# A change to a kernel

A Trainium2 kernel in Tile. Each change is traced through the code before it is run; then its result is given, and at the end why.

## The inputs

From the reference program:

~~~python
D_MODEL = 2048
BATCH = 1
SEQ = 256
DEPTH = 2
HEAD_DIM = 128
GRID_W = 64
QBLK = 128
A_QBLK = 64
EPS = 1e-6
N_HEADS_TOTAL = D_MODEL // HEAD_DIM
A_HEADS = N_HEADS_TOTAL // 2
A_PATTERNS = ((128, 1), (512, 4), (2048, 16))
B_HEADS = N_HEADS_TOTAL - A_HEADS
NA_ROWS_MAX = 8
NA_COLS = 16
C_HEADS = N_HEADS_TOTAL // 2
C_KV_HEADS = C_HEADS // 4
C_WINDOW = 128
D_HEADS = N_HEADS_TOTAL - C_HEADS
D_KV_HEADS = D_HEADS // 4
ROPE_THETA = 10000.0
A_W = A_HEADS * HEAD_DIM
B_W = B_HEADS * HEAD_DIM
C_W = C_HEADS * HEAD_DIM
C_KV_W = C_KV_HEADS * HEAD_DIM
D_W = D_HEADS * HEAD_DIM
D_KV_W = D_KV_HEADS * HEAD_DIM
EVEN_SPLITS = (A_W, A_W, A_W, A_W, B_W, B_W, B_W, B_W)
ODD_SPLITS = (C_W, C_KV_W, C_KV_W, C_W, D_W, D_KV_W, D_KV_W, D_W)
EVEN_IN = sum(EVEN_SPLITS)
ODD_IN = sum(ODD_SPLITS)
EVEN_MIX = A_W + B_W
ODD_MIX = C_W + D_W
kernel_name = 'hybrid_dilated_neighbourhood_sink_axial_encoder'
_drawn_inputs = setup_inputs
def setup_inputs(seed: int = 0) -> dict:
    key = jax.random.key(seed)
    ks = jax.random.split(key, 12)
    n_even = (DEPTH + 1) // 2
    n_odd = DEPTH // 2
    nrm = jax.random.normal
    f32 = jnp.float32
    return {
        'x': nrm(ks[0], (BATCH, SEQ, D_MODEL), f32),
        'norm_g': 1.0 + 0.02 * nrm(ks[1], (DEPTH, D_MODEL), f32),
        'final_g': 1.0 + 0.02 * nrm(ks[2], (D_MODEL,), f32),
        'w_in_even': nrm(ks[3], (n_even, D_MODEL, EVEN_IN), f32) * D_MODEL ** -0.5,
        'w_out_even': nrm(ks[4], (n_even, EVEN_MIX, D_MODEL), f32) * EVEN_MIX ** -0.5,
        'rpb_b': 0.1 * nrm(ks[5], (n_even, B_HEADS, 2 * NA_ROWS_MAX - 1, 2 * NA_COLS - 1), f32),
        'w_in_odd': nrm(ks[6], (n_odd, D_MODEL, ODD_IN), f32) * D_MODEL ** -0.5,
        'w_out_odd': nrm(ks[7], (n_odd, ODD_MIX, D_MODEL), f32) * ODD_MIX ** -0.5,
        'sinks_c': 0.5 * nrm(ks[8], (n_odd, C_HEADS), f32),
        'qnorm_d': 1.0 + 0.02 * nrm(ks[9], (n_odd, HEAD_DIM), f32),
        'knorm_d': 1.0 + 0.02 * nrm(ks[10], (n_odd, HEAD_DIM), f32),
    }
def setup_inputs(seed=0):
    import zlib
    import numpy as np
    out = dict(_drawn_inputs(seed))
    spreads = {}
    factors = {'norm_g': 7.981,
     'final_g': 2.772,
     'rpb_b': 7.297,
     'sinks_c': 8.0,
     'qnorm_d': 8.0,
     'knorm_d': 8.0}
    for name, (base, spread) in spreads.items():
        noise = np.random.default_rng([zlib.crc32(name.encode()), seed]).standard_normal(out[name].shape)
        drawn = base * np.exp(spread * noise) if base else spread * noise
        out[name] = __import__('jax').numpy.asarray(drawn.astype(out[name].dtype))
    for name, factor in factors.items():
        out[name] = (out[name] * factor).astype(out[name].dtype)
    return out
~~~

## The kernel

This version passes the check below.

~~~python
from contextlib import ExitStack
import numpy as np
import concourse.bass as bass
import concourse.tile as tile
from concourse import mybir
from concourse.masks import make_identity
from concourse._compat import with_exitstack
F32 = mybir.dt.float32
F32R = mybir.dt.float32r
BF16 = mybir.dt.bfloat16
I32 = mybir.dt.int32
U16 = mybir.dt.uint16
AF = mybir.ActivationFunctionType
ALU = mybir.AluOpType
AX = mybir.AxisListType
P = 128
D = 2048
S = 256
HD = 128
KC = D // P
KK = 2
NJ = KC // KK
NN = D // 512
EPS = 1e-6
SCALE = HD ** -0.5
BIG = 1e30
GRID_W = 64
WARM = 15
AHEAD = 2
RPB_R, RPB_C = 15, 31
@with_exitstack
def encoder(ctx, tc, a, out):
    nc = tc.nc
    pool = lambda name, bufs, **kw: ctx.enter_context(tc.tile_pool(name=name, bufs=bufs, **kw))
    const = pool("const", 1)
    big = pool("big", 1)
    wp = pool("wp", 5)
    hp = pool("hp", 3)
    pp = pool("pp", 2)
    tp = pool("tp", 2)
    sm = pool("sm", 4)
    PS = bass.MemoryType.PSUM
    dram = pool("dram", 1, space=bass.MemoryType.DRAM)
    ps_mm = pool("ps_mm", 2, space=PS)
    ps_at = pool("ps_at", 3, space=PS)
    ps_o = pool("ps_o", 1, space=PS)
    class Weights:
        def __init__(self, src, hi=None, lo=None, x=None):
            raw = wp.tile([P, 1024], F32, tag="wraw", name="wraw")
            self.hi = hi or hp.tile([P, 1024], F32R, tag="whi", name="whi")
            self.lo = lo or hp.tile([P, 1024], F32R, tag="wlo", name="wlo")
            cuts = KK if x in (0, 1) else 1
            cols = [slice(i * 1024 // cuts, (i + 1) * 1024 // cuts) for i in range(cuts)]
            if isinstance(src, list):
                for place, piece in src:
                    nc.sync.dma_start(place(raw), piece)
            for i, c in enumerate(cols):
                load = nc.sync.dma_start if x is None else pinned
                if not isinstance(src, list):
                    load(raw[:, c], src[:, c])
                if x is not None and i == 0:
                    pinned(xraw[x], a["xt"][x].rearrange("p (k t) -> p k t", k=KK))
            for i, c in enumerate(cols):
                nc.scalar.copy(self.hi[:, c], raw[:, c])
                nc.vector.tensor_sub(self.lo[:, c], raw[:, c], self.hi[:, c].bitcast(F32))
                if x is not None:
                    for m in (i,) if cuts > 1 else range(KK):
                        k = x * KK + m
                        split(xh[k], xl[k], xraw[x][:, m, :], gcol[:, k : k + 1])
    def side_by_side(left, right):
        for j in range(NJ):
            pieces = []
            for i, group in enumerate((left, right)):
                place = lambda raw, i=i: raw.rearrange("p (k c) -> p k c", k=KK)[:, :, i * S : (i + 1) * S]
                src = group[j // 2].rearrange("p (k c) -> p k c", c=S)
                pieces.append((place, src[:, j % 2 * KK : (j % 2 + 1) * KK]))
            plan.append((pieces, None))
    pin = tc.keep_in_program_order
    plan, ready = [], []
    def weights(ahead=AHEAD):
        while plan and len(ready) <= ahead:
            src, x = plan.pop(0)
            ready.append(Weights(src, x=x))
        return ready.pop(0)
    def pinned(dst, src, **kw):
        tc.keep_in_program_order(nc.sync.dma_start(dst, src, **kw))
    def split(hi, lo, src, scale=None, kept=lambda x: x):
        if scale is None:
            kept(nc.scalar.copy(hi, src))
            nc.vector.tensor_sub(lo, src, hi.bitcast(F32))
        else:
            kept(nc.scalar.mul(hi, src, scale))
            nc.vector.scalar_tensor_tensor(
                out=lo, in0=src, scalar=scale, in1=hi.bitcast(F32), op0=ALU.mult, op1=ALU.subtract
            )
    def mm3(dst, lh, ll, rh, rl, first, last):
        nc.tensor.matmul(dst, lh, rh, start=first, stop=False, skip_group_check=True)
        nc.tensor.matmul(dst, lh, rl, start=False, stop=False, skip_group_check=True)
        nc.tensor.matmul(dst, ll, rh, start=False, stop=last, skip_group_check=True)
    X = [big.tile([P, 4, 2, S], F32R, tag=f"x{k}", name=f"x{k}") for k in range(KC // 4)]
    xx = [X[k // 4][:, k % 4].rearrange("p c t -> p (c t)") for k in range(KC)]
    xh = [X[k // 4][:, k % 4, 0, :] for k in range(KC)]
    xl = [X[k // 4][:, k % 4, 1, :] for k in range(KC)]
    h = [big.tile([P, 2, 512], F32, tag=f"h{n}", name=f"h{n}") for n in range(NN)]
    xraw = [big.tile([P, KK, S], F32, tag=f"mh{j}", name="xraw") for j in range(NJ)]
    gcol = const.tile([P, 2 * KC], F32, tag="gcol", name="gcol")
    nc.scalar.dma_start(gcol, a["norm_g"])
    warm = const.tile([P, 1], F32, tag="warm", name="warm")
    nc.vector.memset(warm, 0.0)
    nc.scalar.activation(warm, warm, AF.Exp)
    idle = tp.tile([P, S], F32R, tag="pth", name="idle", bufs=1)
    nc.vector.memset(idle.bitcast(F32), 0.0)
    ps_idle = ps_o.tile([P, S], F32, tag="o", name="ps_idle")
    for _ in range(WARM):
        nc.tensor.matmul(ps_idle, idle[:, :P], idle, start=True, stop=True, skip_group_check=True)
    ident = const.tile([P, P], F32, tag="ident", name="ident")
    ones = const.tile([P, P], F32, tag="ones", name="ones")
    cosT = const.tile([P, 2, P], F32, tag="cosT", name="cosT")
    sinT = const.tile([P, 2, P], F32, tag="sinT", name="sinT")
    maskB = const.tile([P, S], F32, tag="maskB", name="maskB")
    nsink = const.tile([P, 8], F32, tag="nsink", name="nsink")
    gq = const.tile([P, P], F32, tag="gq", name="gq")
    gk = const.tile([P, P], F32, tag="gk", name="gk")
    def load_h(n):
        x = a["x"].rearrange("(t p) d -> p t d", p=P)
        pinned(h[n], x[:, :, n * 512 : (n + 1) * 512])
    NR = 8 * RPB_R * RPB_C
    rows = dram.tile([GRID_W, NR], F32, tag="rows", name="rows")
    def load_consts():
        pinned(rows, a["rpb_b"].rearrange("h r c -> (h r c)").partition_broadcast(GRID_W))
        pinned(maskB, a["mask_b"])
        pinned(cosT, a["cos"])
        pinned(sinT, a["sin"])
        pinned(gq, a["qnorm_d"].partition_broadcast(P))
        pinned(gk, a["knorm_d"].partition_broadcast(P))
        sink = sm.tile([P, 8], F32, tag="sink", name="sink", bufs=1)
        pinned(sink, a["sinks_c"].partition_broadcast(P))
        nc.gpsimd.tensor_scalar_mul(nsink, sink, -1.0)
    def rsqrt(dst, ss, n, mean):
        x = sm.tile([P, n], F32, tag="rs_x", name="rs_x")
        nc.vector.tensor_scalar(x, ss, mean, EPS, ALU.mult, ALU.add)
        y = sm.tile([P, n], I32, tag="rs_y", name="rs_y")
        nc.vector.tensor_scalar(y, x.bitcast(I32), -0.5, 1597463007.0, ALU.mult, ALU.add)
        y = y.bitcast(F32)
        for it in range(3):
            t = sm.tile([P, n], F32, tag="rs_t", name="rs_t")
            nc.vector.tensor_mul(t, y, y)
            nc.vector.scalar_tensor_tensor(t, t, -0.5, x, ALU.mult, ALU.mult)
            z = dst if it == 2 else sm.tile([P, n], F32, tag="rs_z", name="rs_z")
            nc.vector.scalar_tensor_tensor(z, t, 1.5, y, ALU.add, ALU.mult)
            y = z
    def square_sums(parts, n, t=None):
        for tt in range(2) if t is None else (t,):
            junk = tp.tile([P, 512], BF16, tag="junk", name="junk", bufs=1)
            tc.keep_in_program_order(
                nc.scalar.activation(junk, h[n][:, tt, :], AF.Square, accum_out=parts[:, tt, n : n + 1])
            )
    def row_scale(layer, parts):
        ss = sm.tile([P, 2], F32, tag="ss", name="ss")
        nc.vector.tensor_reduce(ss, parts, AX.X, ALU.add)
        r = const.tile([P, 2], F32, tag=f"rstd{layer}", name=f"rstd{layer}")
        rsqrt(r, ss, 2, 1.0 / D)
        half, minus = [const.tile([P, 2], F32, tag=f"{x}{layer}", name=f"{x}{layer}") for x in ("half", "minus")]
        nc.vector.tensor_scalar_mul(half, r, 0.5)
        nc.vector.tensor_scalar_mul(minus, r, -SCALE)
        return r, half, minus
    def spread_scale(r):
        bc = ps_at.tile([P, S], F32, tag="at", name="ps_bc")
        for tt in range(2):
            t = tp.tile([P, P], F32, tag="rb", name="rb")
            nc.vector.tensor_scalar_mul(t, ones, r[:, tt : tt + 1])
            nc.tensor.transpose(bc[:, tt * P : (tt + 1) * P], t, ident)
        rq = const.tile([P, S], F32, tag="rq", name="rq")
        nc.vector.tensor_scalar_mul(rq, bc, -SCALE)
        return rq
    evac, post, later, bg, held, done, gated = [], [], [], [], [], set(), {}
    live = {"q": 0, "k": 0, "silu": 0, "bias": 0}
    ROOM = {"q": 2, "k": 2, "silu": 3, "bias": 4}
    def advance(queue):
        while queue:
            try:
                next(queue[0])
                return True
            except StopIteration:
                queue.pop(0)
        return False
    def step():
        advance(evac)
        advance(post)
        turn(later)
        turn(jobs)
        attention()
        turning()
    def attention():
        i = 0
        while i < len(bg):
            try:
                beside = next(bg[i])
            except StopIteration:
                bg.pop(i)
                continue
            if not beside:
                return True
            i += 1
        return i > 0
    def drain():
        while evac or post or later or jobs or bg:
            step()
        while turns:
            turning()
    turns = []
    def turning():
        for i, t in enumerate(list(turns)):
            if i and steps[id(turns[i - 1])] < 3:
                break
            steps[id(t)] += 1
            next(t)
        if turns and steps[id(turns[0])] == 6:
            turns.pop(0)
    steps, jobs = {}, []
    def turn(queue):
        for i, job in enumerate(list(queue)):
            if i and steps[id(queue[i - 1])] < 3 or i > 1:
                break
            steps[id(job)] += 1
            try:
                next(job)
            except StopIteration:
                steps[id(job)] = 99
        while queue and steps[id(queue[0])] == 99:
            steps.pop(id(queue.pop(0)))
    def need(pr):
        while pr not in done:
            assert evac or post or later or jobs or bg
            step()
    def take(tag):
        while live[tag] == ROOM[tag]:
            assert attention(), tag
        live[tag] += 1
    def room(tag):
        while live[tag] == ROOM[tag]:
            yield
    def by_feature():
        acc = ps_mm.tile([P, 2, 512], F32, tag="mm", name="ps_f")
        for j in range(KC // 4):
            w = weights()
            for i in range(4):
                k = 4 * j + i
                cols = [slice(i * S + f * P, i * S + (f + 1) * P) for f in range(2)]
                for f, c in enumerate(cols):
                    nc.tensor.matmul(
                        acc[:, f, :], w.hi[:, c], xx[k], start=k == 0, stop=False, skip_group_check=True
                    )
                for f, c in enumerate(cols):
                    nc.tensor.matmul(
                        acc[:, f, :S], w.lo[:, c], xh[k], start=False, stop=k == KC - 1, skip_group_check=True
                    )
            step()
        return acc
    def by_token(width, acc, fg=None):
        n = 1024 // width
        for j in range(KC // n):
            if fg:
                fg(j)
            w = weights()
            for i in range(n):
                k, c = j * n + i, slice(i * width, (i + 1) * width)
                for t in range(2):
                    m = slice(t * P, (t + 1) * P)
                    mm3(acc[t][:, :width], xh[k][:, m], xl[k][:, m], w.hi[:, c], w.lo[:, c], k == 0, k == KC - 1)
            step()
        return acc
    def token_acc():
        acc = ps_mm.tile([P, 2, 512], F32, tag="mm", name="ps_t")
        return [acc[:, t, :] for t in range(2)]
    def pair(tag):
        take(tag)
        return [pp.tile([P, 2, S], F32R, tag=tag + c, name=tag + c, bufs=ROOM[tag]) for c in "hl"]
    def silu_tile():
        take("silu")
        return pp.tile([P, 2, S], F32, tag="silu", name="silu", bufs=ROOM["silu"])
    def values_tile():
        return [pp.tile([P, 2, 512], F32R, tag="v" + c, name="v" + c, bufs=1) for c in "hl"]
    def scaled(acc, rbc):
        f = tp.tile([P, 2, S], F32, tag="tmp", name="qf", bufs=4)
        nc.scalar.copy(f, acc[:, :, S:])
        nc.vector.tensor_add(f, acc[:, :, :S], f)
        nc.vector.tensor_mul(f, f, rbc.unsqueeze(1).to_broadcast([P, 2, S]))
        return f
    def scaled_split(tag, acc, rbc):
        dst = pair(tag)
        split(*dst, scaled(acc, rbc))
        return dst
    def values(dst, acc, r):
        hi, lo = dst
        for t in range(2):
            split(hi[:, t, :], lo[:, t, :], acc[t], r[:, t : t + 1])
    def evict_gates(acc, half, pairs):
        for i, pr in enumerate(pairs):
            g = tp.tile([P, 2, S], F32, tag="tmp", name="gf", bufs=4)
            for t in range(2):
                nc.scalar.mul(g[:, t, :], acc[t][:, i * S : (i + 1) * S], half[:, t : t + 1])
            later.append(gate(g, pr))
            steps[id(later[-1])] = 0
            yield
    def gate(g, pr):
        e = tp.tile([P, 2, S], F32, tag="ge", name="ge")
        tc.keep_in_program_order(nc.scalar.activation(e, g, AF.Tanh))
        nc.vector.scalar_tensor_tensor(g, e, 1.0, g, ALU.add, ALU.mult)
        yield
        halves = tp.tile([P, 2, 2, S], U16, tag="ge", name="gh")
        tc.keep_in_program_order(
            nc.gpsimd.tensor_copy(halves, g.bitcast(U16).rearrange("p t (k s) -> p t s k", s=2))
        )
        yield
        across = g.rearrange("p t k -> p (t k)").bitcast(U16).rearrange("p (s c q) -> p s c q", s=2, c=2)
        for t in range(2):
            pinned(
                across[:, :, :, t * P : (t + 1) * P].rearrange("p s c q -> p (s c) q"),
                halves[:, t].rearrange("p s k -> p (s k)"), transpose=True,
            )
        yield
        yield
        yield
        yield from room("silu")
        s = silu_tile()
        tc.keep_in_program_order(
            nc.gpsimd.tensor_copy(s.bitcast(U16).rearrange("p c (q s) -> p s c q", s=2), across)
        )
        yield
        gated[pr] = s
        yield
    def evict_turned(acc, parts):
        for i, (tag, scale, give) in enumerate(parts):
            f = tp.tile([P, 2, S], F32, tag="tmp", name="tf", bufs=4)
            for t in range(2):
                nc.scalar.mul(f[:, t, :], acc[t][:, i * S : (i + 1) * S], scale[:, t : t + 1])
            jobs.append(turned(f, tag, give))
            steps[id(jobs[-1])] = 0
            yield
    def turned(f, tag, give):
        words = tp.tile([P, 2, S], F32, tag="tmp2", name="tw")
        halves, across = [
            x.rearrange("p t k -> p (t k)").bitcast(U16).rearrange("p (x y z) -> p x y z", x=2, y=2) for x in (words, f)
        ]
        pin(nc.gpsimd.tensor_copy(halves, f.bitcast(U16).rearrange("p t (k s) -> p t s k", s=2)))
        yield
        for t in range(2):
            pinned(
                across[:, :, :, t * P : (t + 1) * P].rearrange("p s c q -> p (s c) q"),
                halves[:, t].rearrange("p s k -> p (s k)"), transpose=True,
            )
        yield
        yield
        yield
        pin(nc.gpsimd.tensor_copy(words.bitcast(U16).rearrange("p c (q s) -> p s c q", s=2), across))
        yield
        yield from room(tag)
        dst = pair(tag)
        split(*dst, words, None, pin)
        yield
        give(dst)
        yield
    def heads_by_token(acc, r):
        q = tp.tile([P, 2, 2, P], F32, tag="tmp", name="rq", bufs=4)
        for t in range(2):
            nc.scalar.mul(q[:, t].rearrange("p a d -> p (a d)"), acc[t], r[:, t : t + 1])
        ss = sm.tile([P, 4], F32, tag="dss", name="dss")
        for i in range(4):
            junk = tp.tile([P, 512], BF16, tag="junk", name="junk", bufs=1)
            nc.scalar.activation(junk[:, :P], q[:, i // 2, i % 2, :], AF.Square, accum_out=ss[:, i : i + 1])
        return q, ss
    def normed_rope(tag, q, ss, g, scale, give, begin):
        rr = sm.tile([P, 4], F32, tag="drr", name="drr")
        rsqrt(rr, ss, 4, 1.0 / HD)
        for i in range(4):
            s = q[:, i // 2, i % 2, :]
            nc.vector.scalar_tensor_tensor(s, s, rr[:, i : i + 1], g, ALU.mult, ALU.mult)
        yield
        u = tp.tile([P, 2, 2, P], F32, tag="tmp2", name="ru")
        w = tp.tile([P, 2, 2, P], F32, tag="tmp2", name="rw")
        for t in range(2):
            if t:
                yield
            nc.vector.tensor_mul(u[:, t], q[:, t], cosT[:, t, :].unsqueeze(1).to_broadcast([P, 2, P]))
            for part in range(2):
                v = lambda x, p: x.rearrange("p a (h c i) -> p a h c i", h=2, c=2)[:, :, :, p, :]
                sn = sinT[:, t, :].rearrange("p (h c i) -> p h c i", h=2, c=2)[:, :, part, :]
                nc.vector.tensor_mul(
                    v(w[:, t], part), v(q[:, t], 1 - part), sn.unsqueeze(1).to_broadcast([P, 2, 2, 32])
                )
        nc.vector.tensor_add(u, u, w)
        yield
        yield
        yield
        yield from room(tag)
        tr = ps_at.tile([P, 2, S], F32, tag="at", name="ps_tr")
        for t in range(2):
            for hh in range(2):
                nc.tensor.transpose(tr[:, hh, t * P : (t + 1) * P], u[:, t, hh, :], ident)
        dst = pair(tag)
        split(*dst, tr, scale)
        give(dst)
        yield
        yield
        begin()
    mh = [big.tile([P, 2, S], F32R, tag=f"mh{i}", name=f"mh{i}") for i in range(8)]
    ml = [big.tile([P, 2, S], F32R, tag=f"ml{i}", name=f"ml{i}") for i in range(8)]
    def bias_table(src):
        take("bias")
        b = pp.tile([P, 2, S], F32, tag="bias", name="bias", bufs=ROOM["bias"])
        pinned(b, src)
        return b
    def bias_rpb(head):
        raw = tp.tile([P, 2, S], F32, tag="rpb", name="rpb", bufs=1)
        for half in range(2):
            for qt in range(2):
                r = 2 * qt + half
                at = head * RPB_R * RPB_C + (7 - r) * RPB_C + 15
                src = bass.AP(
                    rows.tensor, rows.offset + at, [[NR - 1, GRID_W], [RPB_C, 4], [1, GRID_W]]
                )
                pinned(
                    raw[half * GRID_W : (half + 1) * GRID_W, qt, :].rearrange("p (r c) -> p r c", r=4), src
                )
        take("bias")
        b = pp.tile([P, 2, S], F32, tag="bias", name="bias", bufs=ROOM["bias"])
        nc.gpsimd.tensor_tensor(b, maskB.unsqueeze(1).to_broadcast([P, 2, S]), raw, op=ALU.subtract)
        return b
    def attend(idx, q, kv, frees, bias=None, sink=None, shared=False):
        (qh, ql), (kh, kl) = q, kv[0]
        kvh = lambda i: kv[2] if shared else i
        W = S + 1 if sink is not None else S
        st = {}
        def logits(i):
            s = ps_at.tile([P, 2, S], F32, tag="at", name="ps_s")
            n = kvh(i)
            for t in range(2):
                c = slice(t * P, (t + 1) * P)
                mm3(s[:, t, :], qh[:, i, c], ql[:, i, c], kh[:, n, :], kl[:, n, :], True, True)
            mn = sm.tile([P, 2], F32, tag="mn", name="mn")
            if bias is None:
                nc.vector.tensor_reduce(mn, s, AX.X, ALU.min)
                st[i] = s, mn
                return
            t_ = tp.tile([P, 2, S + 8], F32, tag="lg", name="lg")
            if sink is not None:
                c = nsink[:, sink[i] : sink[i] + 1]
                nc.gpsimd.tensor_copy(t_[:, :, S : S + 1], c.unsqueeze(1).to_broadcast([P, 2, 1]))
            for t in range(2):
                nc.vector.tensor_tensor_reduce(
                    t_[:, t, :S], s[:, t, :], bias[i][:, t, :], 1.0,
                    3e38 if sink is None else nsink[:, sink[i] : sink[i] + 1],
                    ALU.add, ALU.min, mn[:, t : t + 1],
                )
            st[i] = t_, mn
        def free(which):
            for tag in filter(which, frees):
                live[tag] -= 1
        def probs(i):
            lg, mn = st[i]
            p = tp.tile([P, 2, S + 8], F32, tag="pr", name="pr")
            den = sm.tile([P, 2], F32, tag="den", name="den")
            for t in range(2):
                nc.scalar.activation(
                    p[:, t, :W], lg[:, t, :W], AF.Exp, bias=mn[:, t : t + 1], scale=-1.0,
                    accum_out=den[:, t : t + 1],
                )
            rd = sm.tile([P, 2], F32, tag="rden", name="rden")
            nc.vector.reciprocal(rd, den)
            for t in range(2):
                if shared:
                    nc.scalar.mul(p[:, t, :S], p[:, t, :S], rd[:, t : t + 1])
                else:
                    nc.vector.tensor_scalar_mul(p[:, t, :S], p[:, t, :S], rd[:, t : t + 1])
            st[i] = p
        def turned(i):
            halves = tp.tile([P, 2, 2, S], U16, tag="lg", name="ph")
            across = tp.tile([P, 2, 2, S], U16, tag="pr", name="pa")
            words = st[i][:, :, :S].bitcast(U16).rearrange("p t (k s) -> p t s k", s=2)
            nc.gpsimd.tensor_copy(halves, words)
            for t in range(2):
                pinned(
                    across[:, :, :, t * P : (t + 1) * P].rearrange("p s c q -> p (s c) q"),
                    halves[:, t].rearrange("p s k -> p (s k)"), transpose=True,
                )
            st[i] = across
        def joined(i):
            words = tp.tile([P, 2, S], F32, tag="lg", name="pt")
            nc.gpsimd.tensor_copy(words.bitcast(U16).rearrange("p c (q s) -> p s c q", s=2), st[i])
            st[i] = words
        def parted(i):
            if i == 0:
                st["p"] = [tp.tile([P, 2, 2, S], F32R, tag="pt" + c, name="pt" + c, bufs=1) for c in "hl"]
            hi, lo = [x[:, :, i, :] for x in st["p"]]
            tc.keep_in_program_order(nc.scalar.copy(hi, st[i]))
            nc.vector.tensor_sub(lo, st[i], hi.bitcast(F32))
        def weigh(heads, o):
            hi, lo = st["p"]
            vh, vl, v0 = kv[1]()
            c = slice(v0 + kvh(heads.start) * P, v0 + kvh(heads.start) * P + P)
            for k in range(2):
                mm3(o[:, heads, :], vh[:, k, c], vl[:, k, c], hi[:, k, heads, :], lo[:, k, heads, :], k == 0, k == 1)
        logits(0)
        yield
        logits(1)
        free(lambda tag: tag != "silu")
        yield
        probs(0)
        yield
        turned(0)
        probs(1)
        yield
        turned(1)
        yield
        joined(0)
        yield
        joined(1)
        parted(0)
        yield
        parted(1)
        yield
        while held or kv[1]() is None:
            yield
        held.append(idx)
        o = ps_o.tile([P, 2, S], F32, tag="o", name="ps_out")
        if not shared:
            weigh(slice(0, 1), o)
        yield True
        weigh(slice(0, 2) if shared else slice(1, 2), o)
        yield True
        while idx not in gated:
            yield True
        m = tp.tile([P, 2, S], F32, tag="tmp", name="mx", bufs=4)
        pin(nc.vector.tensor_mul(m, o, gated.pop(idx)))
        split(mh[idx], ml[idx], m)
        free(lambda tag: tag == "silu")
        done.add(idx)
        yield True
        held.clear()
    def product_out(acc, c, pr, t, first, last, cols=slice(0, 512)):
        for hh in range(2):
            k, n = slice(t * P, (t + 1) * P), slice(hh * 512 + cols.start, hh * 512 + cols.stop)
            mm3(
                acc[:, cols], mh[pr][:, hh, k], ml[pr][:, hh, k], c.hi[:, n], c.lo[:, n],
                first and hh == 0, last and hh == 1,
            )
    def out_accs(kind, n):
        if kind == "even" or n < NN - 1:
            return token_acc()
        return [ps_at.tile([P, 512], F32, tag="at", name="ps_t") for _ in range(2)]
    def add_h(n, t, acc):
        nc.vector.tensor_add(h[n][:, t, :], acc, h[n][:, t, :])
    ORDER = {"even": list(range(8)), "odd": [4, 5, 6, 7, 0, 1, 2, 3]}
    def out_order(kind):
        order = ORDER[kind]
        seq = [(n, pr) for n in range(2) for pr in order[:6]]
        seq += [(n, pr) for pr in order[6:] for n in range(2)] + [(2, pr) for pr in order]
        return seq + [(3, pr) for pr in (order if kind == "even" else order[:4])]
    def out_plan(kind):
        plan.extend((a["w_out_" + kind][n][pr], None) for n, pr in out_order(kind))
    EVEN = ["v 0 g 1", "g 0 v 1", "g 0 v 1", "0 1 v g"]
    for u in range(4):
        for kind in EVEN[u].split():
            if kind == "v":
                plan.extend((a["even_t"][u][j], None if u else j) for j in range(8))
            elif kind == "g":
                side_by_side(a["even_f"][2 * u][2], a["even_f"][2 * u + 1][2])
            else:
                side_by_side(*(a["even_f"][2 * u + int(kind)][i] for i in range(2)))
    out_plan("even")
    for t, fs in ((0, ()), (1, (10, 11)), (2, (12, 13))):
        plan.extend((a["odd_t"][t][j], None) for j in range(8))
        if fs:
            side_by_side(*(a["odd_f"][f] for f in fs))
    for fs in ((0, 1), (2,), (6, 7), (3,), (4,), (8, 9), (5,)):
        if len(fs) == 2:
            side_by_side(*(a["odd_f"][f] for f in fs))
        else:
            plan.extend((a["odd_f"][fs[0]][j], None) for j in range(4))
    out_plan("odd")
    parts0 = sm.tile([P, 2, NN], F32, tag="parts", name="parts")
    scales = {}
    def opening(j):
        if j == 2:
            make_identity(nc, ident)
            nc.gpsimd.memset(ones, 1.0)
        if j > 3:
            load_h(j - 4)
        if j == 7:
            square_sums(parts0, 0)
    def first_scale():
        for n in range(1, NN):
            square_sums(parts0, n)
            yield
        scales[0] = row_scale(0, parts0)
        yield
    v = {}
    def evict_even(u, kind, acc):
        r, half, minus = scales[0]
        if kind == "v":
            tiles = values_tile()
            values(tiles, acc, r)
            yield
            yield
            v[u] = tiles
        elif kind == "g":
            yield from evict_gates(acc, half, (2 * u, 2 * u + 1))
        else:
            p, st = 2 * u + int(kind), {}
            heads = (2 * (p % 4), 2 * (p % 4) + 1)
            bias = [bias_table(a["bias_a"][x]) if p < 4 else bias_rpb(x) for x in heads]
            def begin(dst):
                bg.append(attend(p, st["q"], (dst, lambda: u in v and (*v[u], p % 2 * S) or None), ("q", "k", "silu", "bias", "bias"), bias))
            yield from evict_turned(acc, [("q", minus, lambda dst: st.__setitem__("q", dst)), ("k", r, begin)])
        yield
    def later_consts():
        load_consts()
        yield
    for u in range(4):
        if u == 1:
            bg.append(later_consts())
        for kind in EVEN[u].split():
            if u or kind != "v":
                acc = by_token(512, token_acc())
            else:
                acc = [ps_at.tile([P, 512], F32, tag="at", name="ps_t") for _ in range(2)]
                by_token(512, acc, opening)
                evac.append(first_scale())
            evac.append(evict_even(u, kind, acc))
    def project_out(kind, complete, beside=lambda n, i: None):
        accs, order, count = {}, ORDER[kind], [0] * NN
        for n, pr in out_order(kind):
            if n not in accs:
                need(pr)
                accs[n] = out_accs(kind, n)
            need(pr)
            c = weights()
            for t in range(2):
                product_out(accs[n][t], c, pr, t, pr == order[0], pr == order[-1])
            step()
            beside(n, count[n])
            count[n] += 1
            if count[n] == len(order):
                for t in range(2):
                    add_h(n, t, accs[n][t])
                complete(n)
        drain()
        return accs
    parts1 = sm.tile([P, 2, NN], F32, tag="parts", name="parts")
    def turned_input(n, c):
        halves = tp.tile([P, 2, 2, S], U16, tag="tmp2", name="hh")
        across = tp.tile([P, 2, 2, S], U16, tag="pr", name="ha")
        cols = h[n][:, :, c * S : (c + 1) * S].bitcast(U16)
        nc.gpsimd.tensor_copy(halves, cols.rearrange("p t (k s) -> p t s k", s=2))
        yield
        for t in range(2):
            pinned(
                across[:, :, :, t * P : (t + 1) * P].rearrange("p s c q -> p (s c) q"),
                halves[:, t].rearrange("p s k -> p (s k)"), transpose=True,
            )
        yield
        yield
        words = tp.tile([P, 2, S], F32, tag="rpb", name="hw", bufs=1)
        nc.gpsimd.tensor_copy(words.bitcast(U16).rearrange("p c (q s) -> p s c q", s=2), across)
        yield
        for i in range(2):
            k = 4 * n + 2 * c + i
            split(xh[k], xl[k], words[:, i, :], gcol[:, KC + k : KC + k + 1], tc.keep_in_program_order)
        yield
        yield
    def next_input(n):
        if n < NN - 1:
            for c in range(2):
                turns.append(turned_input(n, c))
                steps[id(turns[-1])] = 0
            square_sums(parts1, n)
            return
        for c in range(2):
            tr = ps_at.tile([P, 2, S], F32, tag="at", name="ps_ht")
            for i in range(2):
                for t in range(2):
                    nc.tensor.transpose(
                        tr[:, i, t * P : (t + 1) * P],
                        h[n][:, t, (2 * c + i) * P : (2 * c + i + 1) * P], ident,
                    )
            for i in range(2):
                k = 4 * n + 2 * c + i
                split(xh[k], xl[k], tr[:, i, :], gcol[:, KC + k : KC + k + 1])
        square_sums(parts1, n)
    def second_scale():
        for _ in range(4):
            yield
        scales[1] = spread_scale(r1)
        yield
    project_out("even", next_input)
    r1, half1, _ = row_scale(1, parts1)
    evac.append(second_scale())
    v = values_tile()
    def part(acc, i):
        return [x[:, i * S : (i + 1) * S] for x in acc]
    def attend_odd(branch, i, st):
        frees = ["q", "silu"] + ["bias", "bias"] * (branch == 0) + ["k"] * (i == 3)
        kv, heads = (st["k"], lambda: (*v, (1 - branch) * S), i // 2), (2 * i, 2 * i + 1)
        bg.append(
            attend(4 * branch + i, st["q", i], kv, frees, st.get(("bias", i)), heads if branch == 0 else None, True)
        )
    def evict_values(acc, branch):
        c = (1 - branch) * S
        values([x[:, :, c : c + S] for x in v], acc, r1)
        yield
    def evict_heads(st, which, acc):
        for i, key in enumerate(which):
            if key is not None:
                q, ss = heads_by_token(part(acc, i), r1)
                g, scale = (gk, 1.0) if key == "k" else (gq, -SCALE)
                give = lambda dst, key=key: st.__setitem__(key, dst)
                begin = (lambda: None) if key == "k" else lambda key=key: attend_odd(1, key[1], st)
                post.append(normed_rope("k" if key == "k" else "q", q, ss, g, scale, give, begin))
            yield
    def evict_odd(i, acc, st):
        st["q", i] = scaled_split("q", acc, scales[1])
        st["bias", i] = [bias_table(a["bias_c"][x]) for x in (2 * i, 2 * i + 1)]
        yield
        yield
        while "k" not in st:
            yield
        attend_odd(0, i, st)
        yield
    def gate_pairs(first):
        evac.append(evict_gates(by_token(512, token_acc()), half1, (first, first + 1)))
    st = {}
    acc = by_token(512, token_acc())
    evac += [evict_heads(st, ("k", None), acc), evict_values(part(acc, 1), 1)]
    for i in (0, 2):
        evac.append(evict_heads(st, (("q", i), ("q", i + 1)), by_token(512, token_acc())))
        gate_pairs(4 + i)
    st = {}
    acc = by_token(512, token_acc())
    evac += [evict_turned(acc, [("k", r1, lambda dst: st.__setitem__("k", dst))]), evict_values(part(acc, 1), 0)]
    for i in range(4):
        evac.append(evict_odd(i, by_feature(), st))
        if i % 2 == 0:
            gate_pairs(i)
    gfin, final = [], []
    parts2 = sm.tile([P, 2, NN], F32, tag="parts", name="parts")
    late = ORDER["odd"][4:]
    def beside(n, i):
        if (n, i) == (2, 0):
            for m in range(NN):
                gfin.append(pp.tile([P, 512], F32, tag="bias", name="gfin", bufs=4))
                nc.sync.dma_start(gfin[m], a["final_g"][m * 512 : (m + 1) * 512].partition_broadcast(P))
        if n == 2 and i % 2:
            j = i // 2
            room = X[j].rearrange("p k c t -> p (k c t)")
            final.append(Weights(a["w_out_odd"][NN - 1][late[j]], room[:, :1024], room[:, 1024:]))
        if (n, i) in ((2, 4), (2, 6), (3, 1)):
            m = i // 2 - 2 if n == 2 else 2
            for t in range(2):
                nc.vector.tensor_mul(h[m][:, t, :], h[m][:, t, :], gfin[m])
    accs = project_out("odd", lambda n: square_sums(parts2, n), beside)[NN - 1]
    full, halves = slice(0, 512), [slice(0, 256), slice(256, 512)]
    sums = sm.tile([P, 2], F32, tag="sums", name="sums", bufs=1)
    nc.vector.tensor_reduce(sums, parts2[:, :, : NN - 1], AX.X, ALU.add)
    nc.vector.tensor_scalar(sums, sums, 1.0 / D, EPS, ALU.mult, ALU.add)
    minus = sm.tile([P, 2], F32, tag="minus", name="minus", bufs=1)
    nc.vector.tensor_scalar_mul(minus, sums, -0.5)
    nc.scalar.activation(warm, sums[:, :1], AF.Sqrt)
    col = lambda name: sm.tile([P, 1], F32, tag="rc_" + name, name="rc_" + name)
    y3 = lambda t, c: h[NN - 1][:, t, c]
    def add_y3(t, c, acc):
        pin(nc.vector.tensor_add(y3(t, c), acc, y3(t, c)))
    def added(t, c, acc, others=None):
        ss = col("ss")
        add_y3(t, c, acc)
        junk = tp.tile([P, 512], BF16, tag="junk", name="junk", bufs=1)
        if others is None:
            pin(nc.scalar.activation(junk[:, c], y3(t, c), AF.Square, accum_out=ss))
        else:
            y = y3(t, c)
            pin(nc.vector.tensor_tensor_reduce(junk[:, c], y, y, 1.0, others, ALU.mult, ALU.add, ss))
        return ss
    def scale_of(ss, t):
        root, y, half, u, r = [col(name) for name in ("root", "y", "half", "u", "r")]
        pin(nc.scalar.activation(root, ss, AF.Sqrt, bias=sums[:, t : t + 1], scale=1.0 / D))
        pin(nc.vector.tensor_scalar(half, ss, -0.5 / D, minus[:, t : t + 1], ALU.mult, ALU.add))
        pin(nc.vector.reciprocal(y, root))
        pin(nc.vector.tensor_scalar(u, y, y, half, ALU.mult, ALU.mult))
        pin(nc.vector.tensor_scalar(r, u, 1.5, y, ALU.add, ALU.mult))
        return r
    def finish(n, t, r, cols=full, scalar=False):
        y = h[n][:, t, cols]
        if n == NN - 1:
            pin(nc.vector.scalar_tensor_tensor(y, y, r, gfin[n][:, cols], ALU.mult, ALU.mult))
        elif scalar:
            pin(nc.scalar.mul(y, y, r))
        else:
            pin(nc.vector.tensor_scalar_mul(y, y, r))
        pin(nc.sync.dma_start(out[t * P : (t + 1) * P, n * 512 + cols.start : n * 512 + cols.stop], y))
    for j, pr in enumerate(late):
        product_out(accs[0], final[j], pr, 0, False, j == 3)
    r = scale_of(added(0, full, accs[0]), 0)
    finish(0, 0, r)
    finish(2, 0, r, scalar=True)
    finish(1, 0, r)
    finish(3, 0, r)
    for j, pr in enumerate(late[:3]):
        product_out(accs[1], final[j], pr, 1, False, j == 2)
    add_y3(1, full, accs[1])
    ends = [ps_at.tile([P, 512], F32, tag="at", name="ps_e"), ps_o.tile([P, 512], F32, tag="o", name="ps_e")]
    ss = None
    for c, z in zip(halves, ends):
        product_out(z, final[3], late[3], 1, True, True, c)
        ss = added(1, c, z[:, c], ss)
    r = scale_of(ss, 1)
    finish(0, 1, r, halves[0])
    finish(0, 1, r, halves[1])
    finish(1, 1, r, scalar=True)
    finish(2, 1, r, scalar=True)
    finish(3, 1, r)
def _constants():
    f = np.float32
    t = np.arange(S)
    d = np.abs(t[:, None] - t[None, :])
    slope = (2.0 ** (-8.0 * np.arange(1, 9, dtype=f) / 8)).astype(f)
    count = sum(((d <= w // 2 // g * g) & (d % g == 0)).astype(f) for w, g in ((128, 1), (512, 4), (2048, 16)))
    log = np.where(count > 0, np.log(np.maximum(count, 1)), f(-BIG)).astype(f)
    dist = slope[:, None, None] * d.astype(f)
    def rows(x):
        n = x.shape[0]
        return np.ascontiguousarray(x.reshape(n, 2, P, S).transpose(0, 2, 1, 3))
    bias_a = rows((dist - log).astype(f))
    bias_c = rows(np.where(d <= 128, dist, f(BIG)).astype(f))
    c = np.arange(GRID_W)
    lo = np.clip(c - 8, 0, GRID_W - 16)
    ok = (c[None, :] >= lo[:, None]) & (c[None, :] < lo[:, None] + 16)
    mask_b = np.tile(np.where(ok, f(0), f(BIG)), (2, 4)).astype(f)
    inv = (f(10000.0) ** (-np.arange(32, dtype=f) / f(32))).astype(f)
    def tab(fn, sign):
        cols = []
        for pos in (t // GRID_W, t % GRID_W):
            v = fn((pos.astype(f)[:, None] * inv[None, :]).astype(f)).astype(f)
            cols += [sign * v, v]
        x = np.concatenate(cols, axis=1).astype(f)
        return np.ascontiguousarray(x.reshape(2, P, P).transpose(1, 0, 2))
    return {"bias_a": bias_a, "bias_c": bias_c, "mask_b": mask_b, "cos": tab(np.cos, f(1)), "sin": tab(np.sin, f(-1))}
def _laid_out(i):
    c = np.ascontiguousarray
    w = i["w_in_even"][0].reshape(D, 2, 4, 4, 256)
    f = np.concatenate([w[:, :, :2], w[:, :, 3:]], axis=2).reshape(4, 4, P, 2, 3, 4, 256)
    even_f = c(f.transpose(3, 5, 4, 0, 2, 1, 6)).reshape(8, 3, 4, P, 1024)
    t = w[:, :, 2].reshape(8, 2, P, 4, 512)
    even_t = c(t.transpose(3, 0, 2, 1, 4)).reshape(4, 8, P, 1024)
    w = i["w_in_odd"][0].reshape(D, 20, 256)
    f = np.concatenate([w[:, 4:6], w[:, :4], w[:, 6:10], w[:, 16:]], axis=1).reshape(4, 4, P, 14, 256)
    odd_f = c(f.transpose(3, 0, 2, 1, 4)).reshape(14, 4, P, 1024)
    t = np.concatenate([w[:, 14:16], w[:, 10:14]], axis=1).reshape(8, 2, P, 3, 512)
    odd_t = c(t.transpose(3, 0, 2, 1, 4)).reshape(3, 8, P, 1024)
    def rows(w):
        return c(w.reshape(8, 2, P, NN, 512).transpose(3, 0, 2, 1, 4)).reshape(NN, 8, P, 1024)
    x = i["x"][0]
    return {
        "x": c(x),
        "xt": c(x.T.reshape(NJ, KK, P, S).transpose(0, 2, 1, 3)).reshape(NJ, P, KK * S),
        "norm_g": c(i["norm_g"].reshape(2, KC, P).transpose(2, 0, 1)).reshape(P, 2 * KC),
        "final_g": c(i["final_g"]),
        "even_f": even_f,
        "even_t": even_t,
        "w_out_even": rows(i["w_out_even"][0]),
        "rpb_b": c(i["rpb_b"][0]),
        "odd_f": odd_f,
        "odd_t": odd_t,
        "w_out_odd": rows(i["w_out_odd"][0]),
        "sinks_c": c(i["sinks_c"][0]),
        "qnorm_d": c(i["qnorm_d"][0]),
        "knorm_d": c(i["knorm_d"][0]),
    }
def kernel(**inputs):
    import concourse.bacc as bacc
    from concourse.bass_utils import run_bass_kernel_spmd
    nc = bacc.Bacc("TRN2", target_bir_lowering=False, num_devices=1)
    arrays, args = {}, {}
    for name, v in {**_laid_out({k: np.asarray(v) for k, v in inputs.items()}), **_constants()}.items():
        arrays[f"in_{name}"] = v
        args[name] = nc.dram_tensor(f"in_{name}", v.shape, mybir.dt.from_np(v.dtype), kind="ExternalInput").ap()
    out = nc.dram_tensor("out_0", (S, D), F32, kind="ExternalOutput").ap()
    with tile.TileContext(nc) as tc:
        encoder(tc, args, out)
    r = run_bass_kernel_spmd(nc, [arrays], core_ids=[0])
    return r.results[0]["out_0"].reshape(1, S, D)
~~~

## The check

Each version is built for the chip and then run in the instruction-level simulator with its race detector on. The run must end, and the outputs must be finite and agree with the reference within bounds. A version can fail by a data race, a semaphore race, a deadlock, NaN or inf, wrong values, a read of memory that it has not written, or a refusal by the build. The simulator fills memory that was never written with NaN and refuses most reads of bytes that still belong to an earlier tile. Tile gives a tile its slot at its first write; tiles of one tag take their slots in the order in which the code first writes them, while other ready work may be reordered; a deadlock over slots is found when the kernel is built.

## Change 1, to the kernel above

~~~diff
--- before.py
+++ after.py
@@ -125,17 +125,25 @@
         x = a["x"].rearrange("(t p) d -> p t d", p=P)
         pinned(h[n], x[:, :, n * 512 : (n + 1) * 512])
     NR = 8 * RPB_R * RPB_C
+    RUN = 5 * RPB_C + GRID_W
     rows = dram.tile([GRID_W, NR], F32, tag="rows", name="rows")
     def load_consts():
-        pinned(rows, a["rpb_b"].rearrange("h r c -> (h r c)").partition_broadcast(GRID_W))
-        pinned(maskB, a["mask_b"])
-        pinned(cosT, a["cos"])
-        pinned(sinT, a["sin"])
-        pinned(gq, a["qnorm_d"].partition_broadcast(P))
-        pinned(gk, a["knorm_d"].partition_broadcast(P))
         sink = sm.tile([P, 8], F32, tag="sink", name="sink", bufs=1)
-        pinned(sink, a["sinks_c"].partition_broadcast(P))
-        nc.gpsimd.tensor_scalar_mul(nsink, sink, -1.0)
+        for dst, src in (
+            (rows, a["rpb_b"].rearrange("h r c -> (h r c)").partition_broadcast(GRID_W)),
+            (maskB, a["mask_b"]),
+            (cosT, a["cos"]),
+            (sinT, a["sin"]),
+            (gq, a["qnorm_d"].partition_broadcast(P)),
+            (gk, a["knorm_d"].partition_broadcast(P)),
+            (sink, a["sinks_c"].partition_broadcast(P)),
+        ):
+            pinned(dst, src)
+            yield
+            yield
+        yield
+        pin(nc.gpsimd.tensor_scalar_mul(nsink, sink, -1.0))
+        yield
     def rsqrt(dst, ss, n, mean):
         x = sm.tile([P, n], F32, tag="rs_x", name="rs_x")
         nc.vector.tensor_scalar(x, ss, mean, EPS, ALU.mult, ALU.add)
@@ -173,7 +181,7 @@
         rq = const.tile([P, S], F32, tag="rq", name="rq")
         nc.vector.tensor_scalar_mul(rq, bc, -SCALE)
         return rq
-    evac, post, later, bg, held, done, gated = [], [], [], [], [], set(), {}
+    evac, post, later, prep, once, bg, held, done, gated = [], [], [], [], [], [], [], set(), {}
     live = {"q": 0, "k": 0, "silu": 0, "bias": 0}
     ROOM = {"q": 2, "k": 2, "silu": 3, "bias": 4}
     def advance(queue):
@@ -187,6 +195,8 @@
     def step():
         advance(evac)
         advance(post)
+        advance(prep)
+        advance(once)
         turn(later)
         turn(jobs)
         attention()
@@ -204,7 +214,7 @@
             i += 1
         return i > 0
     def drain():
-        while evac or post or later or jobs or bg:
+        while evac or post or prep or later or jobs or bg:
             step()
         while turns:
             turning()
@@ -231,7 +241,7 @@
             steps.pop(id(queue.pop(0)))
     def need(pr):
         while pr not in done:
-            assert evac or post or later or jobs or bg
+            assert evac or post or prep or later or jobs or bg
             step()
     def take(tag):
         while live[tag] == ROOM[tag]:
@@ -411,22 +421,32 @@
         b = pp.tile([P, 2, S], F32, tag="bias", name="bias", bufs=ROOM["bias"])
         pinned(b, src)
         return b
-    def bias_rpb(head):
+    def tables(src, keep):
+        for s in src:
+            yield from room("bias")
+            keep.append(bias_table(s))
+            yield
+    def neighbourhoods(first, keep):
         raw = tp.tile([P, 2, S], F32, tag="rpb", name="rpb", bufs=1)
         for half in range(2):
+            at = first * RPB_R * RPB_C + (5 - half) * RPB_C + 15
+            run = bass.AP(rows.tensor, rows.offset + at, [[NR - 1, GRID_W], [RPB_R * RPB_C, 2], [1, RUN]])
+            pinned(raw[half * GRID_W : (half + 1) * GRID_W, :, :RUN], run)
+            yield
+        yield
+        for i in range(2):
+            yield from room("bias")
+            take("bias")
+            b = pp.tile([P, 2, S], F32, tag="bias", name="bias", bufs=ROOM["bias"])
             for qt in range(2):
-                r = 2 * qt + half
-                at = head * RPB_R * RPB_C + (7 - r) * RPB_C + 15
-                src = bass.AP(
-                    rows.tensor, rows.offset + at, [[NR - 1, GRID_W], [RPB_C, 4], [1, GRID_W]]
-                )
-                pinned(
-                    raw[half * GRID_W : (half + 1) * GRID_W, qt, :].rearrange("p (r c) -> p r c", r=4), src
-                )
-        take("bias")
-        b = pp.tile([P, 2, S], F32, tag="bias", name="bias", bufs=ROOM["bias"])
-        nc.gpsimd.tensor_tensor(b, maskB.unsqueeze(1).to_broadcast([P, 2, S]), raw, op=ALU.subtract)
-        return b
+                w = raw[:, i, 2 * (1 - qt) * RPB_C :]
+                window = bass.AP(w.tensor, w.offset, [list(w.ap[0]), [RPB_C, 4], [1, GRID_W]])
+                pin(nc.gpsimd.tensor_tensor(
+                    b[:, qt, :].rearrange("p (r c) -> p r c", r=4), maskB.rearrange("p (r c) -> p r c", r=4), window,
+                    op=ALU.subtract,
+                ))
+            keep.append(b)
+            yield
     def attend(idx, q, kv, frees, bias=None, sink=None, shared=False):
         (qh, ql), (kh, kl) = q, kv[0]
         kvh = lambda i: kv[2] if shared else i
@@ -501,6 +521,8 @@
             c = slice(v0 + kvh(heads.start) * P, v0 + kvh(heads.start) * P + P)
             for k in range(2):
                 mm3(o[:, heads, :], vh[:, k, c], vl[:, k, c], hi[:, k, heads, :], lo[:, k, heads, :], k == 0, k == 1)
+        while bias is not None and len(bias) < 2:
+            yield
         logits(0)
         yield
         logits(1)
@@ -609,17 +631,15 @@
         else:
             p, st = 2 * u + int(kind), {}
             heads = (2 * (p % 4), 2 * (p % 4) + 1)
-            bias = [bias_table(a["bias_a"][x]) if p < 4 else bias_rpb(x) for x in heads]
+            bias = []
+            prep.append(tables([a["bias_a"][x] for x in heads], bias) if p < 4 else neighbourhoods(heads[0], bias))
             def begin(dst):
                 bg.append(attend(p, st["q"], (dst, lambda: u in v and (*v[u], p % 2 * S) or None), ("q", "k", "silu", "bias", "bias"), bias))
             yield from evict_turned(acc, [("q", minus, lambda dst: st.__setitem__("q", dst)), ("k", r, begin)])
         yield
-    def later_consts():
-        load_consts()
-        yield
     for u in range(4):
         if u == 1:
-            bg.append(later_consts())
+            once.append(load_consts())
         for kind in EVEN[u].split():
             if u or kind != "v":
                 acc = by_token(512, token_acc())
~~~

### Trace

1. Hunks in order.
- `RUN = 5 * RPB_C + GRID_W` = 219. `load_consts` becomes a generator: seven pinned loads, two yields after each, then a pinned `nsink` multiply.
- New queues `prep` and `once`. `step()` advances both, while `drain` and `need` test only `prep`.
- `bias_rpb` is replaced by the generator `neighbourhoods` (tags `rpb` with 1 slot, `bias` with 4). `tables` wraps `bias_table`.
- `attend` waits while `len(bias) < 2`. `evict_even` starts with `bias = []` and queues a generator. `later_consts` goes, and `once.append(load_consts())` comes at u == 1.

2. Source addresses. The old load put column `head*465 + (7-r)*31 + 15 - p + 31*r' + c` of row p into `raw[half*64+p, qt, r'*64+c]`, with r = 2qt + half. The new `run` puts column `first*465 + (5-half)*31 + 15 + 465*i + j - p` at `raw[half*64+p, i, j]`. The window starts at j = `2*(1-qt)*31` and adds 31r' + c. For qt=0 the row is 5-half+2 = 7-half, and r = half, so they are equal. For qt=1 the row is 5-half, and r = 2+half gives 7-2-half, again equal. The head is first+i, which matches `heads`. The addressing is the same as before.

3. Bounds. The largest window index is 62 + 93 + 63 = 218, inside the 219 written. Columns 219..255 are never written and never read. The lowest DRAM column is first=0, half=1, p=63: 4*31+15-63 = 76. The highest is first=6, half=0, i=1, j=218, p=0: 2790+155+15+465+218 = 3643, below NR = 3720. No row is left, so no unwritten byte is touched. Both halves together cover 128 partitions.

4. Shapes and operand rules. Destination `raw[64 partitions, 2, :219]` meets source 64 x 2 x 219. In the subtract, output and mask are `[128, 4, 64]`, and the window is `[list(w.ap[0]), [31, 4], [1, 64]]`. Could the overlapping window be illegal? It is a read, and dim 0 keeps the tile's own partition step. The Trainium skill's SBUF page takes partitions from dim 0 and treats later dims as element steps along the partition, which is what is wanted, and 155+63 stays within a 256-element row. Everything is fp32 in SBUF, so GpSimd may touch it. `maskB` holds four repeats of 64, so its rearrangement matches the broadcast used before.

5. Does the dependency tracker see the hand-built SBUF AP? It is made from `w.tensor` and `w.offset`, as the `rows` AP is from `rows.tensor`. The builder's treatment of the SBUF form is not printed. The access names the same tensor that the two DMAs wrote, so nothing in the printed lines leaves the DMA-to-GpSimd edge out.

6. Are constants written before their readers in trace order? `once` starts when u=1 begins, and each `by_token(512)` gives 8 steps. `rows` goes at step 1, `maskB` at 3, `cosT` 5, `sinT` 7, `gq` 9, `gk` 11, `sink` 13, `nsink` at 16. u=1 alone has 32 steps. The first `neighbourhoods` comes for p=4, evicted after the second accumulation of u=2, beyond step 40. `gq`, `cosT` and `nsink` are read only in the odd layer. Omitting `once` from `drain` strands nothing.

7. Does any attend read a short bias list? `bias` is one list per `evict_even` generator, closed over by `begin` and filled through `keep`. `while bias is not None and len(bias) < 2` precedes `logits(0)`. Each entry is appended only after its writes are traced. The odd branch gives a complete two-item list or None.

8. Can the new wait spin for ever? `take` loops on `attention()` without advancing `prep`, and a bias-waiting attend yields None, which makes `attention()` return True. That would be an endless build loop if `take` found its tag full while such an attend stood first. In the even layer `pair` follows `yield from room(tag)`, `silu_tile` follows `room("silu")`, and both new bias sites follow `room("bias")`, each with no yield before the take. So `take` never loops there. `scaled_split` and `evict_odd` may loop, but only after `project_out("even")` drained `prep` and all attends. This closes.

9. Can `room("bias")` stay full? `prep` is FIFO and receives p = 0..7, and attends enter `bg` in the same order. Four live entries mean two earlier pairs. The earliest unfreed pair is complete, so its attend passes the wait, runs both logits and calls `free`. For p=7 that means attend 5 must pass `logits(1)`, and it depends on q, k, its own tables and the attends ahead of it in `bg`, all earlier. `need` and `drain` keep stepping. No cycle.

10. Slots. Tag `rpb`, 1 slot: the next `raw` is written only after the former generator ended, since `advance(prep)` runs the head alone, so all four reads of the old one precede it. `turned_input` also uses `rpb` for `hw`. It starts from `next_input(0)`, after `need(7)`, and `done` for 7 implies that its bias list was filled, so no `raw` read follows. Tag `bias`, 4 slots: `live` falls only after `logits(1)` is traced, when the readers of both tables are in place, so a fifth tile waits on earlier instructions only.

11. Pinned order. The subtracts are pinned on GpSimd among the turn copies. A subtract may wait for a bias slot freed by a Vector read, which was traced earlier. Raw loads on the sync queue wait for subtracts traced earlier. All edges point back. The bytes of `raw` come from two DMAs whose completion Tile waits on.

12. Does slower attention overfill tag `tmp` (4 slots)? Gates hold `g` until silu room. p=0 and p=1 need two table resumes each, fewer than the steps `turned` takes for k. p=4..7 need about five resumes, again fewer than the two turned jobs, unless bias room is short. By p=7, attend 5 reaches its logits near the time p=7 is evicted, so the delay is small and the attend's own start comes later still. The removed forced `attention()` calls could shift `tmp` use slightly. The printed pacing shows no fifth tile ahead of its release, though not every interleaving was run.

13. Names: `pin` is defined before `load_consts` runs, and `prep` and `once` are in the list assignment. No tile grows.

14. Weighing. The addresses agree exactly, each new read is covered by an earlier write, and queue order matches attend order. The riskiest new access is the overlapping `window` over `raw[:, i, ...]`, closed by `RUN` = 219 against a top index of 218. What remains is the builder's handling of that AP and the `tmp` pacing. The forecast is that the version passes.

Verdict before the run: it passes the check (chance of passing: 85 in 100).

### Result

The version passed the check.

## Why change 1 passed

A near version deadlocked:

~~~text
DeadlockException: Deadlock detected!
Tile vh_1616 (needed by I-1618, InstActivation from kernel.py::92) is waiting for a slot of tag 'vh' (without tag= or offset=, a tile's tag is its name) of pool 'pp' (bufs=1); all of that tag's slots are held by vh_504.
Tile ph_1747 (needed by I-1749, InstTensorCopy from kernel.py::500) is waiting for a slot of tag 'lg' of pool 'tp' (bufs=2); all of that tag's slots are held by lg_1694, pt_1590.
Tile ps_t_1830 (needed by I-1838, InstMatmult from kernel.py::97) is waiting for a slot of tag 'mm' of pool 'ps_mm' (bufs=2); all of that tag's slots are held by ps_t_1361, ps_t_1596.
[cut]
~~~

From that version to this one:

~~~diff
--- before.py
+++ after.py
@@ -182,5 +182,5 @@
         nc.vector.tensor_scalar_mul(rq, bc, -SCALE)
         return rq
-    evac, post, later, prep, bg, held, done, gated = [], [], [], [], [], [], set(), {}
+    evac, post, later, prep, once, bg, held, done, gated = [], [], [], [], [], [], [], set(), {}
     live = {"q": 0, "k": 0, "silu": 0, "bias": 0}
     ROOM = {"q": 2, "k": 2, "silu": 3, "bias": 4}
@@ -197,4 +197,5 @@
         advance(post)
         advance(prep)
+        advance(once)
         turn(later)
         turn(jobs)
@@ -639,5 +640,5 @@
     for u in range(4):
         if u == 1:
-            prep.append(load_consts())
+            once.append(load_consts())
         for kind in EVEN[u].split():
             if u or kind != "v":
~~~

The weak point is the value tile: tag `vh` has `bufs=1`, so no `weigh` on one unit's values may depend on an instruction pinned behind the next unit's `values(tiles, acc, r)` writes.

Count steps from the start of u=1. The eviction of p=1 first runs at step 1, after `load_consts` is queued. In the near version its tables therefore stand behind 16 yields in FIFO `prep`, and arrive at steps 17 and 18. `while bias is not None and len(bias) < 2` holds attend 1 until step 18. Its first `weigh`, the ninth resume counted from `logits(0)`, comes at step 26 at the earliest. The u=1 values are evicted at step 25, after three accumulations of 8 steps.

The message fits: `vh_1616` waits for a slot held by `vh_504`. It does not name the reader, so attend 1 is the likely one. The `lg` and `mm` waits are likely consequences.

With `once.append(load_consts())` and `advance(once)`, the tables come at steps 1 and 2. The k job gives at step 9, and `weigh` can be traced at steps 17 and 18, before step 25. These counts are by hand. The deciding rule, one slot per `vh` with a write traced before the old tile's last read, where that read depends on work pinned behind the write (here the scalar copy in `parted`), comes from the code and the message.

The trace in hindsight. The recounted figures stand: top window index 218, highest DRAM column 3643, lowest 76, and `nsink` at step 16. Steps 2 to 4 settle the addressing, and steps 7 to 9 settle the build loops.

The trace missed the margin that mattered. Step 6 times the constants but never asks why they need a queue apart from `prep`. Steps 10 and 12 count tags `rpb`, `bias` and `tmp`, but not `vh` with one slot. Step 12 rests partly on a guess at pacing, and step 5 on unprinted builder behaviour. The pass settles both doubts for this schedule in the simulator. It settles nothing about a chip.

To carry over. When work moves into a FIFO of generators stepped beside the main loop, count the steps until a consumer waiting on it makes its last read of each single-slot tile, and compare with the step that writes that tag again.
